# A change to a kernel

A Trainium2 kernel in raw Bass for eight cores. Each change is traced through the code before it is run; then its result is given, and at the end why.

## The reference

~~~python
import math
import jax, jax.numpy as jnp
from jax import lax
import numpy as np
D_MODEL = 1024
BATCH = 4
SEQ = 4096
DEPTH = 2
D_MIX = D_MODEL
N_MIXERS = 4
D_GROUP = D_MIX // N_MIXERS
HEADS_PER_MIXER = 4
HEAD_DIM = D_GROUP // HEADS_PER_MIXER
CHUNK = 128
CONF_KERNEL = 31
POOL_WINDOWS = (2, 4, 8, 16)
SHORT_KERNEL = 3
N_EXPERTS = 16
N_EXPERT_GROUPS = 4
EXPERTS_PER_GROUP = N_EXPERTS // N_EXPERT_GROUPS
TOP_K = 2
D_EXPERT = 512
D_IN_GMLP = 2 * D_GROUP
D_IN_CONF = 2 * D_GROUP
D_IN_POOL = D_GROUP
D_IN_SCONV = 3 * D_GROUP
D_IN = D_IN_GMLP + D_IN_CONF + D_IN_POOL + D_IN_SCONV
ALPHA = (2 * DEPTH) ** 0.25
BETA = (8 * DEPTH) ** -0.25
LN_EPS = 1e-5
RMS_EPS = 1e-6
kernel_name = "hybrid_gmlp_conformer_pool_shortconv_sharedrouter_moe"
def layer_norm(x, g, b):
    xf = x.astype(jnp.float32)
    mu = jnp.mean(xf, -1, keepdims=True)
    var = jnp.mean(jnp.square(xf - mu), -1, keepdims=True)
    y = (xf - mu) * lax.rsqrt(var + LN_EPS)
    return (y * g.astype(jnp.float32) + b.astype(jnp.float32)).astype(x.dtype)
def group_rms_norm(y, g):
    B_, S_, _ = y.shape
    yf = y.astype(jnp.float32).reshape(B_, S_, N_MIXERS, D_GROUP)
    yf = yf * lax.rsqrt(jnp.mean(jnp.square(yf), -1, keepdims=True) + RMS_EPS)
    return (yf.reshape(B_, S_, D_MIX) * g.astype(jnp.float32)).astype(y.dtype)
def causal_depthwise_conv(x, w):
    K, C = w.shape
    return lax.conv_general_dilated(
        x, w[:, None, :].astype(x.dtype), window_strides=(1,),
        padding=[(K - 1, 0)], dimension_numbers=('NWC', 'WIO', 'NWC'),
        feature_group_count=C)
def spatial_gating_mixer(z, ln_g, ln_b, w_s, b_s):
    u, v = jnp.split(z, 2, axis=-1)
    v = layer_norm(v, ln_g, ln_b)
    B_, S_, _ = v.shape
    v = v.reshape(B_, S_ // CHUNK, CHUNK, HEADS_PER_MIXER, HEAD_DIM)
    mask = jnp.tril(jnp.ones((CHUNK, CHUNK), dtype=bool))
    w = jnp.where(mask, w_s, 0).astype(v.dtype)
    s = jnp.einsum('hts,bnshd->bnthd', w, v) + b_s.T[:, :, None].astype(v.dtype)
    return u * s.reshape(B_, S_, D_GROUP)
def conformer_conv_mixer(z, dw_w, dw_b, ln_g, ln_b, pw):
    a, g = jnp.split(z, 2, axis=-1)
    h = a * jax.nn.sigmoid(g)
    h = causal_depthwise_conv(h, dw_w) + dw_b.astype(h.dtype)
    h = jax.nn.silu(layer_norm(h, ln_g, ln_b))
    return h @ pw
def multiscale_pool_mixer(z, w_grp, scale):
    B_, S_, _ = z.shape
    G = len(POOL_WINDOWS)
    zg = z.astype(jnp.float32).reshape(B_, S_, G, HEAD_DIM)
    csum = jnp.pad(jnp.cumsum(zg, axis=1), ((0, 0), (1, 0), (0, 0), (0, 0)))
    windows = jnp.array(POOL_WINDOWS, dtype=jnp.int32)
    t = jnp.arange(S_, dtype=jnp.int32)[:, None]
    lo_idx = jnp.maximum(t + 1 - windows, 0)
    window_sum = csum[:, 1:] - csum[:, lo_idx, jnp.arange(G)]
    count = jnp.minimum(t + 1, windows).astype(jnp.float32)
    pooled = (window_sum / count[None, :, :, None] - zg).astype(z.dtype)
    y = jnp.einsum('bsgd,gde->bsge', pooled, w_grp).reshape(B_, S_, D_GROUP)
    return y * scale
def short_gated_conv_mixer(z, conv_w):
    b_gate, c_gate, h = jnp.split(z, 3, axis=-1)
    return b_gate * causal_depthwise_conv(c_gate * h, conv_w)
def hybrid_mixer(x, w_in, gm_ln_g, gm_ln_b, gm_w_s, gm_b_s, cf_dw_w, cf_dw_b,
                 cf_ln_g, cf_ln_b, cf_pw, pool_w, pool_scale, sc_w, mix_norm_g, w_o):
    z = x @ w_in
    o1 = D_IN_GMLP
    o2 = o1 + D_IN_CONF
    o3 = o2 + D_IN_POOL
    z_a, z_b, z_c, z_d = z[..., :o1], z[..., o1:o2], z[..., o2:o3], z[..., o3:]
    y = jnp.concatenate([
        spatial_gating_mixer(z_a, gm_ln_g, gm_ln_b, gm_w_s, gm_b_s),
        conformer_conv_mixer(z_b, cf_dw_w, cf_dw_b, cf_ln_g, cf_ln_b, cf_pw),
        multiscale_pool_mixer(z_c, pool_w, pool_scale),
        short_gated_conv_mixer(z_d, sc_w),
    ], axis=-1)
    return group_rms_norm(y, mix_norm_g) @ w_o
def grouped_moe(x, router_w, router_b, w_gate, w_up, w_down):
    B_, S_, D = x.shape
    xt = x.reshape(-1, D)
    logits = (xt @ router_w).astype(jnp.float32)
    sel = logits + router_b.astype(jnp.float32)
    grp = sel.reshape(-1, N_EXPERT_GROUPS, EXPERTS_PER_GROUP)
    grp_score = lax.top_k(grp, TOP_K)[0].sum(-1)
    best = jnp.argmax(grp_score, axis=-1)
    in_group = (jnp.arange(N_EXPERTS) // EXPERTS_PER_GROUP)[None, :] == best[:, None]
    masked = jnp.where(in_group, sel, -jnp.inf)
    _, idx = lax.top_k(masked, TOP_K)
    gates = jax.nn.softmax(jnp.take_along_axis(logits, idx, axis=-1), axis=-1)
    dense_gates = (jax.nn.one_hot(idx, N_EXPERTS, dtype=jnp.float32) * gates[..., None]).sum(1)
    y = jnp.zeros(xt.shape, jnp.float32)
    for e in range(N_EXPERTS):
        h = jax.nn.silu(xt @ w_gate[e]) * (xt @ w_up[e])
        y = y + dense_gates[:, e:e + 1] * (h @ w_down[e]).astype(jnp.float32)
    return y.astype(x.dtype).reshape(B_, S_, D)
def setup_inputs(seed: int = 0) -> dict:
    key = jax.random.key(seed)
    ks = jax.random.split(key, 24)
    L = DEPTH
    def nrm(k, shape, scale):
        return jax.random.normal(k, shape, jnp.float32) * scale
    return {
        "x": nrm(ks[0], (BATCH, SEQ, D_MODEL), 1.0),
        "w_in": nrm(ks[1], (L, D_MODEL, D_IN), D_MODEL ** -0.5),
        "gm_ln_g": 1.0 + nrm(ks[2], (L, D_GROUP), 0.02),
        "gm_ln_b": nrm(ks[3], (L, D_GROUP), 0.02),
        "gm_w_s": nrm(ks[4], (L, HEADS_PER_MIXER, CHUNK, CHUNK), CHUNK ** -0.5),
        "gm_b_s": 1.0 + nrm(ks[5], (L, HEADS_PER_MIXER, CHUNK), 0.02),
        "cf_dw_w": nrm(ks[6], (L, CONF_KERNEL, D_GROUP), CONF_KERNEL ** -0.5),
        "cf_dw_b": nrm(ks[7], (L, D_GROUP), 0.02),
        "cf_ln_g": 1.0 + nrm(ks[8], (L, D_GROUP), 0.02),
        "cf_ln_b": nrm(ks[9], (L, D_GROUP), 0.02),
        "cf_pw": nrm(ks[10], (L, D_GROUP, D_GROUP), D_GROUP ** -0.5),
        "pool_w": nrm(ks[11], (L, len(POOL_WINDOWS), HEAD_DIM, HEAD_DIM), HEAD_DIM ** -0.5),
        "pool_scale": 1.0 + nrm(ks[12], (L, D_GROUP), 0.02),
        "sc_w": nrm(ks[13], (L, SHORT_KERNEL, D_GROUP), SHORT_KERNEL ** -0.5),
        "mix_norm_g": 1.0 + nrm(ks[14], (L, D_MIX), 0.02),
        "w_o": nrm(ks[15], (L, D_MIX, D_MODEL), BETA * D_MIX ** -0.5),
        "ln1_g": 1.0 + nrm(ks[16], (L, D_MODEL), 0.02),
        "ln1_b": nrm(ks[17], (L, D_MODEL), 0.02),
        "router_w": nrm(ks[18], (D_MODEL, N_EXPERTS), D_MODEL ** -0.5),
        "router_b": nrm(ks[19], (N_EXPERTS,), 0.01),
        "exp_w_gate": nrm(ks[20], (L, N_EXPERTS, D_MODEL, D_EXPERT), D_MODEL ** -0.5),
        "exp_w_up": nrm(ks[21], (L, N_EXPERTS, D_MODEL, D_EXPERT), D_MODEL ** -0.5),
        "exp_w_down": nrm(ks[22], (L, N_EXPERTS, D_EXPERT, D_MODEL), BETA * D_EXPERT ** -0.5),
        "ln2_g": 1.0 + nrm(ks[23], (L, D_MODEL), 0.02),
        "ln2_b": nrm(jax.random.fold_in(ks[23], 1), (L, D_MODEL), 0.02),
    }
def reference(x, w_in, gm_ln_g, gm_ln_b, gm_w_s, gm_b_s, cf_dw_w, cf_dw_b, cf_ln_g,
              cf_ln_b, cf_pw, pool_w, pool_scale, sc_w, mix_norm_g, w_o, ln1_g, ln1_b,
              router_w, router_b, exp_w_gate, exp_w_up, exp_w_down, ln2_g, ln2_b):
    for l in range(DEPTH):
        m = hybrid_mixer(x, w_in[l], gm_ln_g[l], gm_ln_b[l], gm_w_s[l], gm_b_s[l],
                         cf_dw_w[l], cf_dw_b[l], cf_ln_g[l], cf_ln_b[l], cf_pw[l],
                         pool_w[l], pool_scale[l], sc_w[l], mix_norm_g[l], w_o[l])
        x = layer_norm(ALPHA * x + m, ln1_g[l], ln1_b[l])
        f = grouped_moe(x, router_w, router_b, exp_w_gate[l], exp_w_up[l], exp_w_down[l])
        x = layer_norm(ALPHA * x + f, ln2_g[l], ln2_b[l])
    return x
~~~

## The kernel

This version passes the check below. Parts that the changes do not touch are left out, as marked.

~~~python
from contextlib import ExitStack
import numpy as np
import concourse.bass as bass
import concourse.mybir as mybir
from concourse.bass_utils import run_bass_kernel_spmd
F32 = mybir.dt.float32
BF16 = mybir.dt.bfloat16
I32 = mybir.dt.int32
ALU = mybir.AluOpType
AF = mybir.ActivationFunctionType
AX = mybir.AxisListType
_DSZ = {F32: 4, BF16: 2, I32: 4}
L = 2
D = 1024
NCORES = 8
SEQ = 4096
TM = 2048
HALO = 128
T = TM + HALO
NT = T // 128
NE = 16
DE = 512
ALPHA = float((2 * L) ** 0.25)
LN_EPS = 1e-5
RMS_EPS = 1e-6
NB = 512
MBLOCKS = [(0, 384), (384, NB), (896, NB), (1408, NB), (1920, 256)]
CAP = 352
GW = 1056
PRE = [e for e in range(NE) if e % 2 == 0 or e == 1]
CT = 3
ROWS = [128, 128, 96]
assert sum(ROWS) == CAP
NSLOT = NE * CAP
WING = [(0, 512), (512, 1024), (1024, 1280), (1280, 2048)]
NTOK = 2
NPP = 86
PP_DW = 0
PP_DWB = 62
PP_CLG = 64
PP_CLB = 66
PP_PSC = 68
PP_SCW = 70
PP_MG = 76
PP_BS = 82
class Ref:
    __slots__ = ("ap", "buf", "box")
    def __init__(self, ap, buf, box):
        self.ap = ap
        self.buf = buf
        self.box = box
    def v(self, fn):
        return Ref(fn(self.ap), self.buf, self.box)
class Buf:
    def __init__(self, handle, name, P, F, dtype):
        self.h = handle
        self.name = name
        self.P = P
        self.F = F
        self.dtype = dtype
        self.esz = _DSZ[dtype]
        self.entries = {}
        self.whole = False
    def __call__(self, f0=0, f1=None, p0=0, p1=None):
        if f1 is None:
            f1 = self.F
        if p1 is None:
            p1 = self.P
        assert 0 <= f0 < f1 <= self.F and 0 <= p0 < p1 <= self.P, (self.name, f0, f1, p0, p1)
        if self.whole:
            return Ref(self.h[p0:p1, f0:f1], self, (0, self.P, 0, self.F * self.esz))
        return Ref(self.h[p0:p1, f0:f1], self, (p0, p1, f0 * self.esz, f1 * self.esz))
class View:
    def __init__(self, buf, f0, dtype, F):
        self.b = buf
        self.off = f0 * buf.esz
        self.esz = _DSZ[dtype]
        self.F = F
        self.ap = buf.h[:, f0:f0 + F * self.esz // buf.esz].bitcast(dtype)
    def __call__(self, f0=0, f1=None, p0=0, p1=128):
        if f1 is None:
            f1 = self.F
        assert 0 <= f0 < f1 <= self.F
        if self.b.whole:
            return Ref(self.ap[p0:p1, f0:f1], self.b, (0, self.b.P, 0, self.b.F * self.b.esz))
        return Ref(self.ap[p0:p1, f0:f1], self.b, (p0, p1, self.off + f0 * self.esz, self.off + f1 * self.esz))
class Dram:
    def __init__(self, ap, name):
        self.ap = ap
        self.name = name
        self.entries = {}
    def rows(self, a, c):
        return Ref(self.ap, self, (0, 1, a, c))
def _ov(a, b):
    return a[0] < b[1] and b[0] < a[1] and a[2] < b[3] and b[2] < a[3]
def _cov(o, i):
    return o[0] <= i[0] and i[1] <= o[1] and o[2] <= i[2] and i[3] <= o[3]
TABLE_SLACK = 25.0
FLEX_SLACK = 1.5
LAT = {"pe": 0.2, "act": 0.06, "dve": 0.06, "pool": 0.1, "sp": 0.05}
def _free(rf):
    n = 1
    for d in rf.ap.shape[1:]:
        n *= d
    return n
def _cost(E, w, r):
    n = max(_free(x) for x in list(w) + list(r)) if E.name != "pe" else _free(w[0])
    if E.name == "pe":
        f = 4.0 if r[0].ap.dtype == F32 else 1.0
        return f * (max(n, 60) / 1950.0 + 0.003)
    if E.name == "act":
        return 0.19 + n * 0.00083
    if E.name == "pool":
        return 0.1 + n * 0.0022
    if len(r) == 1 and r[0].ap.dtype == BF16:
        n //= 2
    return 0.17 + n * 0.00104
def _bytes(E, w, r):
    n = 128
    for x in (list(w) + list(r)):
        if isinstance(x.buf, Dram):
            continue
        n = 128 * (x.box[3] - x.box[2])
        if x.ap.dtype == BF16 and E.name == "pool":
            n *= 2
        break
    return n
class Op:
    __slots__ = ("E", "fn", "w", "r", "dma", "cost", "lat", "preds", "succs", "npred", "prio", "ready", "fin", "tab", "alts")
    def __init__(self, E, fn, w, r, dma, cost, lat, tab=None, alts=None):
        self.E, self.fn, self.w, self.r, self.dma, self.cost, self.lat, self.tab = E, fn, w, r, dma, cost, lat, tab
        self.alts = alts
def _link(ops):
    state = {}
    tail = {}
    last = {}
    members = {}
    for n, op in enumerate(ops):
        if op.dma is not None:
            members.setdefault(op.dma[0], []).append(n)
            if op.dma[2] == 0:
                for k in members.pop(op.dma[0]):
                    last[k] = n
    for n, op in enumerate(ops):
        pre = {}
        for rf in op.r:
            for box, k, wr in state.get(id(rf.buf), ()):
                if wr and k != n and _ov(box, rf.box):
                    pre[k] = 1
        for wf in op.w:
            for box, k, wr in state.get(id(wf.buf), ()):
                if k != n and _ov(box, wf.box):
                    pre[k] = 1
        if op.dma is not None:
            key = op.dma[0]
            if key in tail:
                pre.setdefault(tail[key], 0)
            tail[key] = n
        for wf in op.w:
            lst = state.setdefault(id(wf.buf), [])
            lst[:] = [e for e in lst if not _cov(wf.box, e[0])]
            lst.append((wf.box, n, True))
        for rf in op.r:
            state.setdefault(id(rf.buf), []).append((rf.box, n, False))
        for k in list(pre):
            if pre[k] and k in last and k < last[k] < n:
                pre[last[k]] = 1
        op.preds = pre
def arrange(ops, hop=0.12, dma_gbs=270.0):
    _link(ops)
    N = len(ops)
# ... lines 172 to 180 left out
        best = 0.0
# ... lines 182 to 185 left out
    order = []
    free = {}
    pool = {}
    def homes(op):
        return [op.E.name] if op.alts is None else [E.name for E, c, l in op.alts]
# ... lines 191 to 199 left out
    done = 0
    starts = [0.0] * N
    first = {}
    while done < N:
# ... lines 204 to 240 left out
        for h in homes(op):
            pool[h].remove(n)
            first.pop(h, None)
        if op.alts is not None:
            for E, c, l in op.alts:
                if E.name == e:
                    op.E, op.cost, op.lat = E, c, l
        cost = op.cost
        if op.tab is not None and op.tab != table:
            cost += 1.28
            table = op.tab
        starts[n] = now
        free[e] = now + cost
        if op.dma is not None:
            s = max(now + cost, dma_free)
            dma_free = s + op.dma[1] / (dma_gbs * 1e3)
            fin = dma_free + op.lat
        else:
            fin = now + cost + op.lat
        op.fin = fin
        order.append(n)
        done += 1
        for s in op.succs:
            o = ops[s]
            kind = o.preds[n]
            t = fin if kind else now + cost
            if kind and o.E is not op.E:
                t += hop
            elif kind:
                t += 0.04
            if t > o.ready:
                o.ready = t
            o.npred -= 1
            if o.npred == 0:
                for h in homes(o):
                    pool[h].append(s)
                    first.pop(h, None)
    span = max(op.fin for op in ops)
    return order, starts, span
class Eng:
    def __init__(self, name, eng):
        self.name = name
        self.e = eng
        self.sem = name
        self.ticket = 0
        self.seen = {}
class Emitter:
    def __init__(self, nc, sems):
        self.nc = nc
        self.sems = sems
        self.pe = Eng("pe", nc.tensor)
        self.act = Eng("act", nc.scalar)
        self.dve = Eng("dve", nc.vector)
        self.pool = Eng("pool", nc.gpsimd)
        self.sp = Eng("sp", nc.sync)
        self.dma_count = {}
        self.n_inst = 0
        self.n_wait = 0
        self.rec = None
        self.prog = None
        self.spans = []
        self.plan = []
    def flush(self):
        ops, self.prog = self.prog, None
        order, starts, span = arrange(ops)
        self.spans.append(span)
        self.plan.append([(ops[n], starts[n]) for n in order])
        for n in order:
            o = ops[n]
            if o.dma is not None:
                self._dma(o.E, o.fn, o.dma[0], o.w, o.r, o.dma[2])
            else:
                self.op(o.E, o.fn, o.w, o.r)
    def _collect(self, E, reads, writes, is_dma):
        need = {}
        for r in reads:
            rb = r.box
            for (box, sk, w), val in r.buf.entries.items():
                if w and _ov(box, rb) and need.get(sk, 0) < val:
                    need[sk] = val
        for wr in writes:
            wb = wr.box
            for (box, sk, w), val in wr.buf.entries.items():
                if _ov(box, wb):
                    if sk == E.sem and E.name == "pe" and not is_dma:
                        continue
                    if need.get(sk, 0) < val:
                        need[sk] = val
        return need
    def _waits(self, E, need):
        for sk, val in need.items():
            if E.seen.get(sk, 0) >= val:
                continue
            E.e.wait_ge(self.sems[sk], val)
            E.seen[sk] = val
            self.n_wait += 1
    def _record(self, reads, writes, sk, val):
        for wr in writes:
            ent = wr.buf.entries
            wb = wr.box
            dead = [k for k in ent if _cov(wb, k[0])]
            for k in dead:
                del ent[k]
            ent[(wb, sk, True)] = val
        for r in reads:
            r.buf.entries[(r.box, sk, False)] = val
    def replay(self, rec):
        rec()
    def op(self, E, fn, w=(), r=(), tab=None):
        if self.rec is not None:
            self.rec.append(lambda: self.op(E, fn, w, r, tab))
            return None
        if self.prog is not None:
            if isinstance(E, tuple):
                alts = [(X, _cost(X, w, r), LAT[X.name]) for X in E]
                X, c, l = min(alts, key=lambda a: a[1])
                self.prog.append(Op(X, fn, tuple(w), tuple(r), None, c, l, tab, alts))
            else:
                self.prog.append(Op(E, fn, tuple(w), tuple(r), None, _cost(E, w, r), LAT[E.name], tab))
            return None
        if isinstance(E, tuple):
            E = E[0]
        self._waits(E, self._collect(E, r, w, False))
        ins = fn(E.e)
        E.ticket += 1
        ins.then_inc(self.sems[E.sem], 1)
        self._record(r, w, E.sem, E.ticket)
        self.n_inst += 1
        return ins
    def dma(self, E, out, in_, semkey, w=(), r=(), group_left=0, size=None):
        self._dma(E, lambda e: e.dma_start(out=out, in_=in_), semkey, w, r, group_left, size)
    def scatter(self, out, idx, in_, semkey, w=(), r=(), group_left=0, size=None):
        self._dma(self.pool, lambda e: e.indirect_dma_start(
            out=out, out_offset=bass.IndirectOffsetOnAxis(ap=idx, axis=0), in_=in_, in_offset=None),
            semkey, w, r, group_left, size)
    def gather(self, out, in_, idx, semkey, w=(), r=(), group_left=0):
        self._dma(self.pool, lambda e: e.indirect_dma_start(
            out=out, out_offset=None, in_=in_, in_offset=bass.IndirectOffsetOnAxis(ap=idx, axis=0)),
            semkey, w, r, group_left)
    def gather_add(self, out, in_, idx, semkey, w=(), r=(), group_left=0):
        self._dma(self.pool, lambda e: e.indirect_dma_start(
            out=out, out_offset=None, in_=in_, in_offset=bass.IndirectOffsetOnAxis(ap=idx, axis=0),
            compute_op=ALU.add), semkey, w, r, group_left, 128 * 8192)
    def branch_in(self, tag, bufs):
        engs = [self.pe, self.act, self.dve, self.pool, self.sp]
        saved = [(E.sem, E.ticket, dict(E.seen)) for E in engs], [(b, dict(b.entries)) for b in bufs]
        for E in engs:
            E.sem = E.name + tag
            E.ticket = 0
        return saved
    def branch_out(self, tag, saved, dkeys):
        engs = [self.pe, self.act, self.dve, self.pool, self.sp]
        for E in engs:
            for X in engs:
                if X.ticket and E.seen.get(X.sem, 0) < X.ticket:
                    E.e.wait_ge(self.sems[X.sem], X.ticket)
            for k in dkeys:
                if self.dma_count.get(k, 0) and E.seen.get(k, 0) < self.dma_count[k]:
                    E.e.wait_ge(self.sems[k], self.dma_count[k])
        for E, (sk, tk, seen) in zip(engs, saved[0]):
            E.sem, E.ticket, E.seen = sk, tk, seen
        for b, ent in saved[1]:
            b.entries = ent
    def _dma(self, E, start, semkey, w, r, group_left, size=None):
        if self.rec is not None:
            self.rec.append(lambda: self._dma(E, start, semkey, w, r, group_left, size))
            return None
        if self.prog is not None:
            self.prog.append(Op(E, start, tuple(w), tuple(r), (semkey, size or _bytes(E, w, r), group_left),
                                1.0 if E.name == "pool" else 0.1, 2.0))
            return None
        self._waits(E, self._collect(E, r, w, True))
        ins = start(E.e)
        c = self.dma_count.get(semkey, 0) + 16
        self.dma_count[semkey] = c
        ins.then_inc(self.sems[semkey], 16)
        self._record(r, w, semkey, c + 16 * group_left)
        self.n_inst += 1
        return ins
def build(n_layers=L, stop=None):
    nc = bass.Bass("TRN2", target_bir_lowering=False, dynamic_dma_scratch_size=4096)
    def din(name, shape):
        return nc.dram_tensor(name, list(shape), F32, kind="ExternalInput").ap()
    x_d = din("x", [T, D])
    ident_d = din("ident", [128, 128])
    maskT_d = din("maskT", [128, 128])
    rcfix_d = din("rcfix", [128, 32])
    invw_d = din("invw", [128, 2])
    hflag_d = din("hflag", [128, 1])
    vmask_d = din("vmask", [128, 1])
    rbb_d = din("rbb", [128, NE])
    ebase_d = din("ebase", [128, NE])
    trash_d = din("trash", [128, 2 * NT])
    pp_d = din("pp", [L, 128, NPP])
    bc3_d = din("bc3", [L, 128, 768])
    lnp_d = din("lnp", [L, 128, 4096])
    gmwT_d = din("gmwT", [L, 128, 512])
    pbd_d = din("pbd", [L, 256, 128])
    wm_d = din("wm", [L, 128, 24576])
    cf_pw_d = din("cf_pw", [L, 256, 256])
    rw_d = din("router_w", [D, NE])
    ew_d = din("exp_w", [L, NE, 128, 12288])
    out_d = nc.dram_tensor("out", [TM, D], F32, kind="ExternalOutput").ap()
    xgD = Dram(nc.dram_tensor("xg", [NSLOT + 2 * T, GW // 2], F32, kind="Internal").ap(), "xg")
    ygD = [Dram(nc.dram_tensor("yg%d" % l, [NSLOT + 1, D], F32, kind="Internal").ap(), "yg%d" % l) for l in range(L)]
    ewD = [Dram(nc.dram_tensor("ew%d" % l, [NE, 128, 12288], BF16, kind="Internal").ap(), "ew%d" % l) for l in range(L)]
    tok = [Dram(None, "tok%d" % k) for k in range(NTOK)]
    gtok = Dram(None, "gtok")
    wmD = Dram(nc.dram_tensor("wm1", [128, 24576], BF16, kind="Internal").ap(), "wm1")
    with ExitStack() as st:
        allbufs = [xgD] + ygD + ewD + tok + [gtok, wmD]
        def sb(name, F, dt=F32, P=128):
            h = st.enter_context(nc.sbuf_tensor("s_" + name, [P, F], dt))
            bf = Buf(h, name, P, F, dt)
            allbufs.append(bf)
            return bf
        def ps(name, F, dt=F32):
            h = st.enter_context(nc.psum_tensor(name, [128, F], dt))
            bf = Buf(h, name, 128, F, dt)
            bf.whole = True
            allbufs.append(bf)
            return bf
        semnames = ["pe", "act", "dve", "pool", "sp", "dx0", "dx1", "dx2", "dx3", "dx4", "dc", "dpar",
                    "dwm0", "dwm1", "dwm2", "dwm3", "dwm4", "dwn0", "dwn1", "dwn2", "dwn3", "dwn4",
                    "dwg0", "dwu0", "dwd0", "dwg1", "dwu1", "dwd1",
                    "dwgp0", "dwup0", "dwdp0", "dwgp1", "dwup1", "dwdp1", "dout", "dln2", "dcp", "dcp2", "dparp",
                    "dz", "dyz0", "dyz1", "dsc0", "dsc1", "dew0", "dew1", "dxg0", "dxg1", "dy0", "dy1", "dy2", "dy3",
                    ] + ["dg%d" % k for k in range(2 * NT)]
        for l in range(L):
            semnames += [k + "_f%d" % l for k in ("pe", "act", "dve", "pool", "sp",
                                                  "dwgp0", "dwup0", "dwdp0", "dwgp1", "dwup1", "dwdp1",
                                                  "dwn0", "dwn1", "dwn2", "dwn3", "dwn4")]
        sems = {k: st.enter_context(nc.semaphore(k)) for k in semnames}
        em = Emitter(nc, sems)
        em.prog = []
        PE, ACT, DVE, POOL, SP = em.pe, em.act, em.dve, em.pool, em.sp
        xtok = sb("xtok", NT * D)
        xy = sb("xy", 12312, BF16)
# ... lines 479 to 482 left out
        ppb = sb("ppb", NPP)
        identb = sb("identb", 128, BF16)
        maskT = sb("maskT", 128)
        ones = sb("ones", 128)
# ... lines 487 to 494 left out
        SW = NB + 30
        ZL0, CH0, TM0, AC0 = 0, 0, 2, 5
        XB0 = 7 * SW
        scr = sb("scr", 768 + 4 * D)
        scrb = sb("scrb", 1536 + 4 * GW, BF16)
        HBW = 30 + NB + 2
        hbb = sb("hbb", 2 * HBW, BF16)
        sm = sb("sm", 308)
        cry = sb("cry", 38)
        def SG(k, nb):
            return scr(k * nb, (k + 1) * nb)
        XL0 = 2600
        xrow = [[View(scrb, 1536 + t * GW, BF16, GW) for t in range(4)],
                [View(scr, XL0 + t * GW // 2, BF16, GW) for t in range(4)]]
        xrowf = [View(scrb, 1536, F32, 2 * GW), View(scr, XL0, F32, 2 * GW)]
        xbx = [View(scr, XB0 + k * D // 2, BF16, D) for k in range(2)]
        invw = lambda a=0, c=2, p0=0, p1=128: cry(34 + a, 34 + c, p0, p1)
        hflag, vmask = (lambda: cry(36, 37)), (lambda: cry(37, 38))
        cz = [cry(j * 15, j * 15 + 15) for j in range(2)]
        cc = [cry(30 + j * 2, 32 + j * 2) for j in range(2)]
        rb = sb("rb", 10 * 64)
        gov = sb("gov", NT * NE)
        gai = sb("gai", 2 * NT, I32)
        gsl = sb("gsl", 6)
        sci = sb("sci", 2 * NT, I32)
        trash = sb("trash", 2 * NT)
        ebase = sb("ebase", NE)
        mka = sb("mka", 144, BF16)
        flag = sb("flag", L, I32)
        trib = sb("trib", 128, BF16)
        onesb = sb("onesb", 128, BF16)
        xgS = [(lambda a, c, o=o: xy(o + a, o + c)) for o in (6156, 0)]
        xgG = [View(xy, o, F32, CT * 516) for o in (6156, 0)]
        xgT = [(lambda a, c, o=o: xy(o + a, o + c)) for o in (9252, 3096)]
        ybs = [(lambda a=0, c=D, p=128, k=k: scr(2 * CAP + k * D + a, 2 * CAP + k * D + c, 0, p)) for k in range(4)]
        def wmS(a=0, c=512):
            return gtmp(a, c)
        ACC = [lambda a, c, p0=0, p1=128, k=k: scr((AC0 + k) * SW + a, (AC0 + k) * SW + c, p0, p1) for k in range(2)]
        def S(i, f0=0, f1=SW, p0=0, p1=128):
            return scr(i * SW + f0, i * SW + f1, p0, p1)
        B = [ps("pb%d" % i, 512) for i in range(6)]
        pTs = [ps("pT%d" % i, 1024, BF16) for i in range(2)]
        rbank = View(pTs[0], 0, F32, 512)
        def mm(out, lhsT, rhs, start, stop):
            em.op(PE, lambda e: e.matmul(out.ap, lhsT.ap, rhs.ap, start=start, stop=stop), w=[out], r=[lhsT, rhs])
        def act(out, in_, func, bias=None, scale=None, extra_r=()):
            kw = {}
            if bias is not None:
                kw["bias"] = bias.ap if isinstance(bias, Ref) else bias
            if scale is not None:
                kw["scale"] = scale.ap if isinstance(scale, Ref) else scale
            rr = [in_] + [a for a in (bias, scale) if isinstance(a, Ref)] + list(extra_r)
            em.op(ACT, lambda e: e.activation(out=out.ap, in_=in_.ap, func=func, **kw), w=[out], r=rr,
                  tab={AF.Ln: "ln", AF.Exp: "ln", AF.Silu: "silu", AF.Tanh: "silu"}.get(func))
        def tt(E, out, a, b, op):
            em.op(E, lambda e: e.tensor_tensor(out=out.ap, in0=a.ap, in1=b.ap, op=op), w=[out], r=[a, b])
        def ts(E, out, a, s1, op0, s2=None, op1=None):
            rr = [a] + [s for s in (s1, s2) if isinstance(s, Ref)]
            a1 = s1.ap if isinstance(s1, Ref) else s1
            a2 = s2.ap if isinstance(s2, Ref) else s2
            if op1 is None:
                em.op(E, lambda e: e.tensor_scalar(out=out.ap, in0=a.ap, scalar1=a1, scalar2=None, op0=op0), w=[out], r=rr)
            else:
                em.op(E, lambda e: e.tensor_scalar(out=out.ap, in0=a.ap, scalar1=a1, scalar2=a2, op0=op0, op1=op1),
                      w=[out], r=rr)
        def stt(E, out, a, s, b, op0, op1):
            rr = [a, b] + ([s] if isinstance(s, Ref) else [])
            sv = s.ap if isinstance(s, Ref) else s
            em.op(E, lambda e: e.scalar_tensor_tensor(out=out.ap, in0=a.ap, scalar=sv, in1=b.ap, op0=op0, op1=op1),
                  w=[out], r=rr)
        def zero(rf):
            em.op(DVE, lambda e: e.memset(rf.ap, 0.0), w=[rf])
        VP, AD = (DVE, POOL), (ACT, DVE)
        def vt(out, a, b, op):
            em.op(VP, lambda e: (e.scalar_tensor_tensor(out=out.ap, in0=a.ap, scalar=1.0, in1=b.ap, op0=ALU.mult, op1=op)
                                 if e is DVE.e else e.tensor_tensor(out=out.ap, in0=a.ap, in1=b.ap, op=op)),
                  w=[out], r=[a, b])
        def cpy(E, out, in_):
            if isinstance(E, tuple):
                em.op(E, lambda e: (e.copy if e is ACT.e else e.tensor_copy)(out=out.ap, in_=in_.ap), w=[out], r=[in_])
            elif E is ACT:
                em.op(E, lambda e: e.copy(out=out.ap, in_=in_.ap), w=[out], r=[in_])
            else:
                em.op(E, lambda e: e.tensor_copy(out=out.ap, in_=in_.ap), w=[out], r=[in_])
        def powm(out, in_, n):
            act(out, in_, AF.Ln)
            act(out, out, AF.Exp, scale=-0.5)
        def xloc(t0):
            b = 0 if t0 < 384 else 1 + (t0 - 384) // NB
            return b, t0 - MBLOCKS[b][0], MBLOCKS[b][1], (b % 2) * 8 * NB
        def xT_tok(t0, n, kc):
            b, c0, nb, o = xloc(t0)
            assert c0 + n <= nb
            return xy(o + kc * nb + c0, o + kc * nb + c0 + n)
        def xtile(i, f0=0, f1=D):
            return xtok(i * D + f0, i * D + f1)
        def pipeline(items, stages):
            n, m = len(items), len(stages)
            for step in range(n + m - 1):
                for k in range(m - 1, -1, -1):
                    idx = step - k
                    if 0 <= idx < n:
                        stages[k](idx, items[idx])
        def SMT(i, a, c):
            return sm(i * 16 + a, i * 16 + c)
        def ln_stages(goff, ring0=0):
            def sA(r, i):
                for c in range(2):
                    em.op(DVE, lambda e, c=c: e.bn_stats(out=SMT(i, c * 6, c * 6 + 6).ap, in_=xtile(i, c * 512, (c + 1) * 512).ap),
                          w=[SMT(i, c * 6, c * 6 + 6)], r=[xtile(i, c * 512, (c + 1) * 512)])
                em.op(DVE, lambda e: e.bn_aggr(out=SMT(i, 12, 14).ap, in_=SMT(i, 0, 12).ap), w=[SMT(i, 12, 14)],
                      r=[SMT(i, 0, 12)])
                ts(DVE, SMT(i, 0, 1), SMT(i, 13, 14), LN_EPS, ALU.add)
            def sB(r, i):
                powm(SMT(i, 14, 15), SMT(i, 0, 1), 1)
                stt(DVE, SMT(i, 15, 16), SMT(i, 12, 13), -1.0, SMT(i, 14, 15), ALU.mult, ALU.mult)
            def sC(r, i):
                act(xtile(i), xtile(i), AF.Identity, bias=SMT(i, 15, 16), scale=SMT(i, 14, 15))
            def sD(r, i):
                tt(VP, xtile(i), xtile(i), lnp(goff, goff + D), ALU.mult)
                tt(VP, xtile(i), xtile(i), lnp(goff + D, goff + 2 * D), ALU.add)
            return [sA, sB, sC, sD]
        def xT_stages(scale0=None, alpha_after=False, pt_fixed=None, rows=None):
            rows = rows or xrow[0]
            def sE(r, i):
                xb = rows[r % len(rows)]
                if scale0 is not None and i == 0:
                    act(xb(0, D), xtile(i), AF.Identity, scale=scale0)
                elif alpha_after:
                    act(xb(0, D), xtile(i), AF.Identity, scale=1.0 / ALPHA)
                else:
                    cpy(ACT, xb(0, D), xtile(i))
            def sF(r, i):
                xb = rows[r % len(rows)]
                pT = pTs[r % 2 if pt_fixed is None else pt_fixed]
                for kc in range(8):
                    em.op(PE, lambda e, kc=kc: e.transpose(out=pT(kc * 128, (kc + 1) * 128).ap, in_=xb(kc * 128, (kc + 1) * 128).ap,
                                                    identity=identb().ap),
                          w=[pT(kc * 128, (kc + 1) * 128)], r=[xb(kc * 128, (kc + 1) * 128), identb()])
            def sG(r, i):
                pT = pTs[r % 2 if pt_fixed is None else pt_fixed]
                b, c0, nb, o = xloc(i * 128)
                dst = xy(o, o + 8 * nb).v(
                    lambda ap: ap.rearrange("p (k t) -> p k t", k=8)[:, :, c0:c0 + 128])
                src = pT().v(lambda ap: ap.rearrange("p (k t) -> p k t", k=8))
                cpy(AD, dst, src)
            return [sE, sF, sG]
        def rms_group(yf, nb, gcol, c0):
            sq, sq1 = S(TM0 + 2, 0, nb), S(TM0 + 1, 0, nb)
            act(sq, yf[0], AF.Square)
            act(sq1, yf[1], AF.Square)
            vt(sq, sq, sq1, ALU.add)
            mm(B[4](0, nb), ones(), sq, True, True)
            ve = S(TM0 + 1, 0, nb)
            ts(DVE, ve, B[4](0, nb), 1.0 / 256.0, ALU.mult, RMS_EPS, ALU.add)
            powm(ve, ve, nb)
            for j in range(2):
                stt(DVE, yT((c0 + j) * nb, (c0 + j + 1) * nb), yf[j], ppb(gcol + j, gcol + j + 1), ve, ALU.mult, ALU.mult)
        cl = [(maskT, maskT_d), (rcfix, rcfix_d), (invw, invw_d), (hflag, hflag_d), (vmask, vmask_d), (rbb, rbb_d),
              (ebase, ebase_d), (trash, trash_d)]
        for n, (bf, d) in enumerate(cl):
            em.dma(SP, bf().ap, d, "dc", w=[bf()], group_left=len(cl) - 1 - n)
        def x_in(b, after=()):
            t0, nb = MBLOCKS[b]
            for i in range(t0 // 128, (t0 + nb) // 128):
                em.dma(SP, xtile(i).ap, x_d[i * 128:(i + 1) * 128, :], "dx%d" % b, w=[xtile(i), gtok.rows(i, i + 1)], r=after,
                       group_left=(t0 + nb) // 128 - 1 - i)
        x_in(0)
        x_in(1)
        em.dma(POOL, rwb().ap.rearrange("p (k n) -> p k n", k=8), rw_d.rearrange("(k p) n -> p k n", p=128), "dcp",
               w=[rwb()])
        em.dma(POOL, identb().ap, ident_d, "dcp2", w=[identb()])
        em.op(DVE, lambda e: e.memset(ones().ap, 1.0), w=[ones()])
        em.op(DVE, lambda e: e.memset(onesb().ap, 1.0), w=[onesb()])
        tt(DVE, trib(), maskT(), identb(), ALU.subtract)
        em.op(DVE, lambda e: e.memset(gov().ap, 0.0), w=[gov()])
        for xf in xrowf:
            zero(xf(0, 2 * GW))
        WCUT = [c0 * 8 for c0, c1 in WING] + [16384, 24576]
        def load_layer_weights(l, tag="", only=None):
            for q in range(5):
                if only is not None and q not in only:
                    continue
                c0, c1 = WCUT[q], WCUT[q + 1]
                if l == 0:
                    em.dma(POOL, wbuf(c0, c1).ap, wm_d[l, :, c0:c1], "dwm%d" % q, w=[wbuf(c0, c1)])
                else:
                    em.dma(SP, wbuf(c0, c1).ap, wmD.ap[:, c0:c1], "dwn%d%s" % (q, tag), w=[wbuf(c0, c1)], r=[wmD.rows(0, 4)],
                           size=(c1 - c0) * 256)
        def load_layer_params(l):
            lst = [(SP, ppb(), pp_d[l]), (SP, bc3(), bc3_d[l]), (SP, lnp(0, 2048), lnp_d[l, :, 0:2048]), (SP, wmS(), gmwT_d[l])]
            n = len(lst)
            for k, (E, rf, d) in enumerate(lst):
                em.dma(E, rf.ap, d, "dpar", w=[rf], group_left=n - 1 - k)
            em.dma(POOL, pwb().ap.rearrange("p (k n) -> p k n", k=2),
                   cf_pw_d[l].rearrange("(k p) n -> p k n", p=128), "dparp", w=[pwb()], group_left=1)
            em.dma(POOL, pbd().ap.rearrange("p (k n) -> p k n", k=2),
                   pbd_d[l].rearrange("(k p) n -> p k n", p=128), "dparp", w=[pbd()], group_left=0)
            ts(DVE, lnp(0, 2048), lnp(0, 2048), ALPHA, ALU.mult)
            for q in range(0, 62, 16):
                m = min(16, 62 - q)
                dst = dgm(q * 128, (q + m) * 128).v(lambda ap: ap.rearrange("p (k c) -> p k c", c=128))
                idv = identb().v(lambda ap: ap.rearrange("p (o c) -> p o c", o=1).to_broadcast([128, m, 128]))
                wv_ = ppb(PP_DW + q, PP_DW + q + m).v(
                    lambda ap: ap.rearrange("p (k o) -> p k o", o=1).to_broadcast([128, m, 128]))
                tt(POOL, dst, idv, wv_, ALU.mult)
            tt(DVE, wmT().v(lambda ap: ap.rearrange("p (h t) -> p h t", h=4)),
               wmS().v(lambda ap: ap.rearrange("p (h t) -> p h t", h=4)),
               maskT().v(lambda ap: ap.rearrange("p (o t) -> p o t", o=1).to_broadcast([128, 4, 128])), ALU.mult)
        ncast = [0]
        def cast_expert(l, e, after=()):
            for h in range(2):
                k = ncast[0] % NTOK
                ncast[0] += 1
                em.dma(POOL, ewD[l].ap[e, h * 64:(h + 1) * 64, :], ew_d[l, e, h * 64:(h + 1) * 64, :], "dew%d" % k,
                       w=[ewD[l].rows(2 * e + h, 2 * e + h + 1), tok[k].rows(0, 1)], r=after, size=64 * 12288 * 6)
        def load_expert(l, e, tag=""):
            s = e % 2
            base = s * 12288
            if tag or e not in PRE:
                for q in range(3):
                    em.dma(POOL, wbuf(base + q * 4096, base + (q + 1) * 4096).ap, ew_d[l, e, :, q * 4096:(q + 1) * 4096],
                           "dw%sp%d%s" % ("gud"[q], s, tag), w=[wbuf(base + q * 4096, base + (q + 1) * 4096)])
                return
            for q in range(3):
                em.dma(SP, wbuf(base + q * 4096, base + (q + 1) * 4096).ap, ewD[l].ap[e, :, q * 4096:(q + 1) * 4096],
                       "dw%s%d%s" % ("gud"[q], s, tag), w=[wbuf(base + q * 4096, base + (q + 1) * 4096)],
                       r=[ewD[l].rows(2 * e, 2 * e + 2)], size=128 * 4096 * 2)
        load_layer_weights(0)
        load_layer_params(0)
        def X_section(b):
            t0, nb = MBLOCKS[b]
            pipeline(list(range(t0 // 128, (t0 + nb) // 128)), xT_stages(pt_fixed=0, rows=xbx))
        x_in(2, [wbuf(16384, 24576)])
        for h in range(2):
            em.dma(SP, xgD.ap[0:NSLOT, h * GW // 4:(h + 1) * GW // 4].rearrange("(j p) d -> p j d", p=128),
                   gov(0, GW // 4).ap.rearrange("p (o d) -> p o d", o=1).to_broadcast([128, NSLOT // 128, GW // 4]), "dz",
                   w=[xgD.rows(1000 * h, 1000 * h + 1000)], r=[gov(), xtile(8)], group_left=1 - h, size=NSLOT * GW)
        x_in(3, [xgD.rows(0, 2000)])
        x_in(4, [xgD.rows(0, 2000)])
        for l in range(L):
            em.dma(SP, ygD[l].ap[NSLOT:NSLOT + 1, :].rearrange("p (h d) -> p h d", h=4),
                   gov(0, 256, 0, 1).ap.rearrange("p (o d) -> p o d", o=1).to_broadcast([1, 4, 256]), "dyz%d" % l,
                   w=[ygD[l].rows(NSLOT, NSLOT + 1)], r=[gov(), xtile(NT - 1)], size=4096)
        for e in PRE:
            cast_expert(0, e, [gtok.rows(NT - 1, NT)])
        for h in range(4):
            k = ncast[0] % NTOK
            ncast[0] += 1
            em.dma(POOL, wmD.ap[h * 32:(h + 1) * 32, :], wm_d[1, h * 32:(h + 1) * 32, :], "dew%d" % k,
                   w=[wmD.rows(h, h + 1), tok[k].rows(0, 1)], r=[gtok.rows(NT - 1, NT)], size=32 * 24576 * 6)
        def win(kc, c0, c1):
            for (g0_, g1_) in WING:
                if g0_ <= c0 and c1 <= g1_:
                    o = g0_ * 8 + kc * (g1_ - g0_) - g0_
                    return wbuf(o + c0, o + c1)
        def wo(kc, c0, c1):
            return wbuf(16384 + kc * 1024 + c0, 16384 + kc * 1024 + c1)
        zrot = [0]
        def zbank():
            b = B[2 + zrot[0] % 2]
            zrot[0] += 1
            return b
        def zmm(bank, t0, nb, col0):
            for kc in range(8):
                mm(bank(0, nb), win(kc, col0, col0 + 128), xT_tok(t0, nb, kc), kc == 0, kc == 7)
        def finish_dump():
            for i in range(1, NT):
                em.dma(SP, out_d[(i - 1) * 128:i * 128, :], xtile(i).ap, "dout", r=[xtile(i)])
            SP.e.wait_ge(sems["dout"], em.dma_count["dout"])
            build.stats = (em.n_inst, em.n_wait)
        if stop == "setup":
            finish_dump()
            return nc
        def c_gather(k, i, yg):
            c = k * NT + i
            gc = gai(2 * i + k, 2 * i + k + 1)
            em.gather_add(xtile(i).ap, yg.ap, gc.ap, "dg%d" % (i + NT * k), w=[xtile(i), gtok.rows(i, i + 1)],
                          r=[yg.rows(0, NSLOT + 1), gc, xtile(i)])
        nblk = len(MBLOCKS)
        for l in range(n_layers):
            for j in range(2):
                zero(hbb(j * HBW, j * HBW + 30))
                zero(cz[j])
                zero(cc[j])
            last = (l == n_layers - 1)
            def tiles_of(b):
                t0, nb = MBLOCKS[b]
                return list(range(1 if last and b == 0 else t0 // 128, (t0 + nb) // 128))
            def G_section(b):
                t0, nb = MBLOCKS[b]
                tiles = tiles_of(b)
                GS = 272
                def g_bufs(r):
                    p = r % 2
                    p = 0
                    pUV, pS_ = B[0], B[1]
                    sl = [(lambda a, c: gtmp(a, c)), (lambda a, c: gtmp(256 + a, 256 + c)), (lambda a, c: gtmp(a, c))]
                    u_sb, vn, yg = sl[0](0, 256), sl[1](0, 256), sl[2](0, 256)
                    q = lambda a, c: sm(GS + a, GS + c)
                    vb = lambda a, c: scrb(1024 + a, 1024 + c)
                    return pUV, pS_, sl, u_sb, vn, yg, q, vb, pTs[1]
                def g0(r, i):
                    pUV = g_bufs(r)[0]
                    for kc in range(8):
                        mm(pUV(), xT_tok(i * 128, 128, kc), win(kc, 0, 512), kc == 0, kc == 7)
                def g1(r, i):
                    pUV, pS_, sl, u_sb, vn, yg, q, vb, pT = g_bufs(r)
                    cpy(AD, gtmp(0, 512), pUV(0, 512))
                def g2(r, i):
                    pUV, pS_, sl, u_sb, vn, yg, q, vb, pT = g_bufs(r)
                    em.op(DVE, lambda e: e.bn_stats(out=q(0, 6).ap, in_=vn.ap), w=[q(0, 6)], r=[vn])
                    em.op(DVE, lambda e: e.bn_aggr(out=q(6, 8).ap, in_=q(0, 6).ap), w=[q(6, 8)], r=[q(0, 6)])
                    ts(DVE, q(8, 9), q(7, 8), LN_EPS, ALU.add)
                def g3(r, i):
                    pUV, pS_, sl, u_sb, vn, yg, q, vb, pT = g_bufs(r)
                    powm(q(9, 10), q(8, 9), 1)
                def g4(r, i):
                    pUV, pS_, sl, u_sb, vn, yg, q, vb, pT = g_bufs(r)
                    ts(DVE, vn, vn, q(6, 7), ALU.subtract, q(9, 10), ALU.mult)
                    tt(DVE, vn, vn, bc3(0, 256), ALU.mult)
                    tt(DVE, vb(0, 256), vn, bc3(256, 512), ALU.add)
                def g5(r, i):
                    pUV, pS_, sl, u_sb, vn, yg, q, vb, pT = g_bufs(r)
                    for h in range(4):
                        mm(pS_(64 * h, 64 * h + 64), wmT(128 * h, 128 * h + 128), vb(64 * h, 64 * h + 64), True, True)
                def g6(r, i):
                    pUV, pS_, sl, u_sb, vn, yg, q, vb, pT = g_bufs(r)
                    for h in range(4):
                        stt(DVE, sl[2](64 * h, 64 * h + 64), pS_(64 * h, 64 * h + 64), ppb(PP_BS + h, PP_BS + h + 1),
                            sl[0](64 * h, 64 * h + 64), ALU.add, ALU.mult)
                    em.op(DVE, lambda e: e.bn_stats(out=q(10, 16).ap, in_=yg.ap), w=[q(10, 16)], r=[yg])
                    em.op(DVE, lambda e: e.bn_aggr(out=q(16, 18).ap, in_=q(10, 16).ap), w=[q(16, 18)], r=[q(10, 16)])
                    stt(DVE, q(18, 19), q(16, 17), q(16, 17), q(17, 18), ALU.mult, ALU.add)
                    ts(DVE, q(18, 19), q(18, 19), RMS_EPS, ALU.add)
                def g7(r, i):
                    pUV, pS_, sl, u_sb, vn, yg, q, vb, pT = g_bufs(r)
                    powm(q(19, 20), q(18, 19), 1)
                    stt(DVE, vb(256, 512), yg, q(19, 20), bc3(512, 768), ALU.mult, ALU.mult)
                def g8(r, i):
                    pUV, pS_, sl, u_sb, vn, yg, q, vb, pT = g_bufs(r)
                    for c in range(2):
                        em.op(PE, lambda e, c=c: e.transpose(out=pT(c * 128, (c + 1) * 128).ap,
                                                        in_=vb(256 + c * 128, 256 + (c + 1) * 128).ap,
                                                        identity=identb().ap),
                              w=[pT(c * 128, (c + 1) * 128)], r=[vb(256 + c * 128, 256 + (c + 1) * 128), identb()])
                def g9(r, i):
                    pT = g_bufs(r)[8]
                    c0 = i * 128 - t0
                    dst = yT(0, 2 * nb).v(lambda ap: ap.rearrange("p (k t) -> p k t", k=2)[:, :, c0:c0 + 128])
                    cpy(AD, dst, pT(0, 256).v(lambda ap: ap.rearrange("p (k t) -> p k t", k=2)))
# ... lines 846 to 935 left out
                def zmm_to(bank, col0):
                    zmm(bank, t0, nb, col0)
                    return bank
# ... lines 939 to 962 left out
            def O0_section(b):
                t0, nb = MBLOCKS[b]
                tiles = tiles_of(b)
                for r, i in enumerate(tiles):
                    c0 = i * 128 - t0
                    banks = (B[0], B[1]) if r % 2 == 0 else (B[2], B[3])
                    for nh in range(2):
                        for kc in range(8):
                            mm(banks[nh](), yT(kc * nb + c0, kc * nb + c0 + 128), wo(kc, nh * 512, (nh + 1) * 512),
                               kc == 0, kc == 7)
                        stt(DVE, xtile(i, nh * 512, (nh + 1) * 512), xtile(i, nh * 512, (nh + 1) * 512), ALPHA, banks[nh](),
                            ALU.mult, ALU.add)
            def A_section(b):
                tiles = tiles_of(b)
                pipeline(tiles, ln_stages(0) + xT_stages(alpha_after=True, pt_fixed=0, rows=xrow[b == nblk - 1]))
# ... lines 978 to 1000 left out
                def rmax(out, in_, f):
                    em.op(DVE, lambda e: e.reduce_max(out=out.ap, in_=in_.ap.rearrange("p (a f) -> p a f", f=f), axis=AX.X),
                          w=[out], r=[in_])
                def rsum(out, in_):
                    em.op(DVE, lambda e: e.reduce_sum(out=out.ap, in_=in_.ap.rearrange("p (a f) -> p a f", f=NE), axis=AX.X),
                          w=[out], r=[in_])
# ... lines 1007 to 1047 left out
                def gcol(q):
                    rf = xf(0, nt * GW // 2).v(
                        lambda ap: ap.rearrange("p (t c) -> p t c", t=nt)[:, :, D // 2 + q:D // 2 + q + 1])
                    rf.box = xr[0](D, GW).box[:3] + (xr[nt - 1](D, GW).box[3],)
                    return rf
# ... lines 1053 to 1091 left out
            def C_section(b):
                t0, nb = MBLOCKS[b]
                tiles = list(range(t0 // 128, (t0 + nb) // 128))
                pipeline(tiles, ln_stages(2048) + xT_stages(scale0=hflag(), pt_fixed=0, rows=xbx))
# ... lines 1096 to 1124 left out
            def x_load(e):
                s = e % 2
                em.dma(SP, xgG[s](0, 2 * 516).ap.rearrange("p (j d) -> p j d", j=2),
                       xgD.ap[e * CAP:e * CAP + 256, 0:516].rearrange("(j p) d -> p j d", p=128), "dxg%d" % s,
                       w=[xgS[s](0, 2 * 1032)], r=[xgD.rows(0, 2000)], group_left=1)
                em.dma(SP, xgG[s](2 * 516, 3 * 516, 0, 96).ap,
                       xgD.ap[e * CAP + 256:(e + 1) * CAP, 0:516], "dxg%d" % s,
                       w=[xgS[s](2 * 1032, 3 * 1032)], r=[xgD.rows(0, 2000)])
# ... lines 1133 to 1194 left out
            for E in (PE, ACT, DVE, POOL, SP):
                em._waits(E, em._collect(E, [flag(l, l + 1, 0, 1)], [], True))
            over = nc.values_load(flag(l, l + 1, 0, 1).ap, min_val=0, max_val=1,
                                  skip_runtime_bounds_check_because="the comparison that writes it gives 0 or 1")
# ... lines 1199 to 1238 left out
        def c_out(r, i):
            em.dma(SP, out_d[(i - 1) * 128:i * 128, :], xtile(i).ap, "dout", r=[xtile(i)])
        gbuf = [View(wbuf, k * 2 * D, F32, D) for k in range(12)]
        def f_gather(r, i):
            for k in range(2):
                c = k * NT + i
                g = gbuf[(r % 6) * 2 + k]
                gc = gai(2 * i + k, 2 * i + k + 1)
                em.gather(g().ap, yg.ap, gc.ap, "dg%d" % c, w=[g()], r=[yg.rows(0, NSLOT + 1), gc])
        def f_add(r, i):
            for k in range(2):
                vt(xtile(i), gbuf[(r % 6) * 2 + k](), xtile(i), ALU.add)
        pipeline(list(range(1, NT)), [f_gather, f_add] + ln_stages(2048) + [c_out])
        em.flush()
        SP.e.wait_ge(sems["dout"], em.dma_count["dout"])
        build.stats = (em.n_inst, em.n_wait)
        build.em = em
    return nc
_CACHE = {}
# ... lines 1258 to 1351 left out
~~~

## The check

Each version is built for the chip and then run in the instruction-level simulator with its race detector on. The run must end, and the outputs must be finite and agree with the reference within bounds. A version can fail by a data race, a semaphore race, a deadlock, NaN or inf, wrong values, a read of memory that it has not written, or a refusal by the build. The simulator fills memory that was never written with NaN and refuses most reads of bytes that still belong to an earlier tile.

## Change 1, to the kernel above

~~~diff
--- before.py
+++ after.py
@@ -441,14 +441,14 @@
     rw_d = din("router_w", [D, NE])
     ew_d = din("exp_w", [L, NE, 128, 12288])
     out_d = nc.dram_tensor("out", [TM, D], F32, kind="ExternalOutput").ap()
-    xgD = Dram(nc.dram_tensor("xg", [NSLOT + 2 * T, GW // 2], F32, kind="Internal").ap(), "xg")
+    xgDs = [Dram(nc.dram_tensor("xg%d" % l, [NSLOT + 2 * T, GW // 2], F32, kind="Internal").ap(), "xg%d" % l) for l in range(L)]
     ygD = [Dram(nc.dram_tensor("yg%d" % l, [NSLOT + 1, D], F32, kind="Internal").ap(), "yg%d" % l) for l in range(L)]
     ewD = [Dram(nc.dram_tensor("ew%d" % l, [NE, 128, 12288], BF16, kind="Internal").ap(), "ew%d" % l) for l in range(L)]
     tok = [Dram(None, "tok%d" % k) for k in range(NTOK)]
     gtok = Dram(None, "gtok")
     wmD = Dram(nc.dram_tensor("wm1", [128, 24576], BF16, kind="Internal").ap(), "wm1")
     with ExitStack() as st:
-        allbufs = [xgD] + ygD + ewD + tok + [gtok, wmD]
+        allbufs = xgDs + ygD + ewD + tok + [gtok, wmD]
         def sb(name, F, dt=F32, P=128):
             h = st.enter_context(nc.sbuf_tensor("s_" + name, [P, F], dt))
             bf = Buf(h, name, P, F, dt)
@@ -726,12 +726,12 @@
             t0, nb = MBLOCKS[b]
             pipeline(list(range(t0 // 128, (t0 + nb) // 128)), xT_stages(pt_fixed=0, rows=xbx))
         x_in(2, [wbuf(16384, 24576)])
-        for h in range(2):
-            em.dma(SP, xgD.ap[0:NSLOT, h * GW // 4:(h + 1) * GW // 4].rearrange("(j p) d -> p j d", p=128),
-                   gov(0, GW // 4).ap.rearrange("p (o d) -> p o d", o=1).to_broadcast([128, NSLOT // 128, GW // 4]), "dz",
-                   w=[xgD.rows(1000 * h, 1000 * h + 1000)], r=[gov(), xtile(8)], group_left=1 - h, size=NSLOT * GW)
-        x_in(3, [xgD.rows(0, 2000)])
-        x_in(4, [xgD.rows(0, 2000)])
+        for l in range(L):
+            em.dma(SP, xgDs[l].ap[0:NSLOT, D // 2:GW // 2].rearrange("(p j) d -> p j d", p=128),
+                   gov(0, 16).ap.rearrange("p (o d) -> p o d", o=1).to_broadcast([128, NSLOT // 128, 16]), "dz",
+                   w=[xgDs[l].rows(0, 1000), xgDs[l].rows(1000, 2000)], r=[gov(), xtile(8)], group_left=1 - l, size=NSLOT * 256)
+        x_in(3, [xgDs[1].rows(0, 2000)])
+        x_in(4, [xgDs[1].rows(0, 2000)])
         for l in range(L):
             em.dma(SP, ygD[l].ap[NSLOT:NSLOT + 1, :].rearrange("p (h d) -> p h d", h=4),
                    gov(0, 256, 0, 1).ap.rearrange("p (o d) -> p o d", o=1).to_broadcast([1, 4, 256]), "dyz%d" % l,
@@ -778,6 +778,7 @@
                 zero(cz[j])
                 zero(cc[j])
             last = (l == n_layers - 1)
+            xgD = xgDs[l]
             def tiles_of(b):
                 t0, nb = MBLOCKS[b]
                 return list(range(1 if last and b == 0 else t0 // 128, (t0 + nb) // 128))
~~~

### Trace

1. The hunks in order.
   - The single `xgD` becomes a list `xgDs`, one DRAM tensor per layer, `[NSLOT + 2 * T, GW // 2]` F32 each.
   - `allbufs` takes both tensors.
   - The start-up fill changes. It was two SP DMAs over columns 0:264 and 264:528 of rows 0:NSLOT. It is now one DMA per layer over columns `D // 2:GW // 2` = 512:528, with source `gov(0, 16)`, view `(p j)`, and semaphore `dz`. Each DMA records both row boxes.
   - `x_in(3)` and `x_in(4)` now depend on `xgDs[1]`.
   - Inside the layer loop, `xgD = xgDs[l]` is bound.

2. Sizes. NSLOT = 16 * 352 = 5632, T = 2176, 2 * T = 4352, and rows = 9984. A row is 528 * 4 = 2112 bytes, so each tensor is about 21 MB of DRAM. The second copy is small beside 24 GiB of HBM. SBUF and PSUM do not change.

3. Is the new fill DMA well formed? The destination is `[5632, 16]` viewed as `(p j) d` with p = 128, which gives j = 44 and shape [128, 44, 16]. The source is `gov(0, 16)`, [128, 16], broadcast to [128, 44, 16]. `gov` is NT * NE = 272 columns wide, so 0:16 is in range, and `memset(gov().ap, 0.0)` writes it earlier in program order. The read of `gov()` is declared, so SP waits for that DVE ticket. Partition is dim 0 on the SBUF side. Each run is 64 bytes, and 44 * 128 = 5632 of them over 16 engines is 352 each, far below 65,535. Both operands are F32, so SP makes no cast. This hunk is legal.

4. Do the two fills share `dz` safely? Layer 0 has `group_left=1`: c = 16, recorded value 16 + 16 = 32. Layer 1 has `group_left=0`: c = 32, recorded 32. A reader of either tensor therefore waits for `dz` at 32, which needs both DMAs complete. No intermediate value is used, and no third DMA increments `dz`. The group closes at 0, as the `members` logic in `_link` expects.

5. Do the row boxes still cover the accesses? The boxes are rows (0,1000) and (1000,2000) on each tensor. `x_load` reads `xgD.rows(0, 2000)`, which overlaps both. The scatter declarations lie in R_section, partly left out. With the same numbering and a per-layer object, they meet the same two boxes as before.

6. Does the name `xgD` resolve? It is now assigned only in the loop of `build`. The uses before the loop, in `allbufs`, the fill and `x_in(3)`/`x_in(4)`, are all renamed. `x_load` is defined inside the loop and evaluates `xgD.ap` when it is called, so layer 0 uses `xgDs[0]` and layer 1 uses `xgDs[1]`. No printed line uses it after the loop.

7. Which ordering went away? Layer 1's scatter formerly met layer 0's reads of the same tensor. It now targets a different tensor, so there is no write-after-read pair in DRAM. The dispatch data of layer 1 comes from `xtile`, updated by layer 0's `gather_add`, which itself depends on layer 0's expert outputs. Reuse of scatter semaphores stays behind that data chain in the printed dependencies.

8. Who writes the bytes that `x_load` reads? It reads rows `e * CAP` to `e * CAP + 256`, columns 0:516, then rows up to `(e + 1) * CAP`, columns 0:516. For e = 0 that is rows 0:352. For e = 7 it is rows 2464:2816, and for e = 15 it is rows 5280:5632. All 5632 slots are read across the layer.

9. The new fill writes only columns 512:528. Of the columns read, 512:516 are zero-filled and 0:512 are not. Columns 0:512 F32 are the 1024 bf16 activations. Their only remaining writer is the scatter of routed tokens.

10. Can the scatter fill every slot? Each token takes TOP_K = 2 slots, so at most 2 * 2176 = 4352 rows are scattered per layer. Some of those go to trash rows when they are masked or over capacity. Slots number 5632, so at least 5632 - 4352 = 1280 remain without activation data in each layer, whatever the routing. In layer 1 tile 0 is dropped by `tiles_of`, leaving 16 * 128 * 2 = 4096 rows at most and at least 1536 empty slots. The earlier code covered these bytes with both halves 0:264 and 264:528 of one tensor. The second tensor also loses any leftover of layer 0.

11. Could another line supply columns 0:512? `zero(xf(0, 2 * GW))` clears SBUF row buffers, not DRAM. The tensors are `kind="Internal"`, so the host gives no initial value. The printed writers of this DRAM tensor are only the fill; the scatter is in R_section. The count in step 10 bounds it at one row per assignment, so empty rows stay unwritten.

12. Where do those bytes go? The `x_load` DMA copies them to `xgG[s]`, aliased as `xgS[s]` in `xy`. Never-written memory holds NaN here, and `x_load` reads it in the empty rows. x_turn is partly left out, but the rows must be turned to put D on partitions for the expert matmuls. Under the Trainium skill's TensorE page a PE transpose is `out = in.T @ identity`. Computed as a product, NaN * 0 in one row would spread to the other tokens' columns. Whether the simulator moves values without arithmetic is not shown.

13. If the transpose keeps rows separate, is the NaN harmless? Empty-slot outputs would sit in `yg` rows that no index names, and dropped assignments can use row NSLOT, zeroed through `dyz`. The final output might then be finite. The zeroed gate column does not clean the row: NaN * 0 is NaN. Matmul, Silu and evacuation would still run on the empty slots, in every expert with spare capacity.

14. The fallback branch avoids slots only when `flag` says over capacity. The normal path runs `x_load` over every expert.

15. Weighing. The names, semaphore values, fill shape and cross-layer orders close. The lost initialisation of columns 0:512 is certain on every schedule, with at least 1280 unwritten rows in the first layer. It is met first when layer 0's `x_load` reads unwritten rows. The root is a read of unwritten DRAM. Since that memory is represented as NaN, the forecast is that NaN shows in the computation. A refusal of the read itself is the nearest alternative, and a pass would need isolation of the NaN rows and no check on intermediates.

Verdict before the run: it produces NaN or inf (chance of passing: 14 in 100).

### Result

The version produced NaN or inf.

~~~text
NonfiniteError: xg0 has 45056 nan elements, 90.95607235142118%
~~~

## Trying a fix

Steps 9 and 10 found this fault. 45056 is 88 * 512, and 90.956% of 96 * 516 = 49536, so `x_load`'s third piece met 88 unfilled rows of `xg0`. A repair must zero columns 0:512 too, in both tensors, since `xg1` has the same gap.

~~~diff
--- before.py
+++ after.py
@@ -728,7 +728,8 @@
         x_in(2, [wbuf(16384, 24576)])
         for l in range(L):
-            em.dma(SP, xgDs[l].ap[0:NSLOT, D // 2:GW // 2].rearrange("(p j) d -> p j d", p=128),
-                   gov(0, 16).ap.rearrange("p (o d) -> p o d", o=1).to_broadcast([128, NSLOT // 128, 16]), "dz",
-                   w=[xgDs[l].rows(0, 1000), xgDs[l].rows(1000, 2000)], r=[gov(), xtile(8)], group_left=1 - l, size=NSLOT * 256)
+            for h in range(2):
+                em.dma(SP, xgDs[l].ap[0:NSLOT, h * GW // 4:(h + 1) * GW // 4].rearrange("(p j) d -> p j d", p=128),
+                       gov(0, GW // 4).ap.rearrange("p (o d) -> p o d", o=1).to_broadcast([128, NSLOT // 128, GW // 4]), "dz",
+                       w=[xgDs[l].rows(1000 * h, 1000 * h + 1000)], r=[gov(), xtile(8)], group_left=3 - 2 * l - h, size=NSLOT * GW)
         x_in(3, [xgDs[1].rows(0, 2000)])
         x_in(4, [xgDs[1].rows(0, 2000)])
~~~

Columns 0:264 and 264:528 of all 5632 slots are zeroed in both tensors before any scatter. The four DMAs share `dz` with `group_left` 3, 2, 1, 0, so every record is 64 and disjoint row boxes keep one fill from waiting on another. `gov` has 272 columns, enough for 264. The remaining risk is a race in layer 1 that the NaN hid, likely in left-out scatter lines that lost their order behind layer 0's reads; the data chain should supply it. Chance of passing: 88 in 100.

The patched version passed the check.

The run confirms that filling columns 0:528 of both tensors removes the NaN, and it shows no race behind it; the patched version was not run on a chip. The patch cures the fault and keeps one tensor per layer. It gives up the narrowed fill: `x_load` reads 0:516, so two halves of 258 columns would also cover it. That the fills precede "any scatter" is a guess at left-out lines.

## Why change 1 failed

A read like `x_load`'s must find every byte written, and a scatter whose rows depend on the routing initialises no slot for certain. An `Internal` tensor has no initial value, and the rule that unwritten memory is NaN is the check's own. Before the change the two halves of the start-up fill gave every slot row its full width.

Whether a chip would be harmed is unclear and not run. Stale bytes there matter only if an empty row reaches other tokens, and the turning of the rows is left out.

The trace in hindsight. The forecast was right. Steps 9 to 11 decided it, and they hold. Step 12 calls x_turn partly left out, but no line of it is printed. The statement about trash rows in step 10 rests on left-out lines of R_section, but the bound does not need it. The spread through the transpose was left open in step 12; the NaN was already in the data read from `xg0`, so the failure did not need that spread, and it stays unsettled. The patched version passes with one tensor per layer, which agrees with steps 4 to 7: the shared semaphore, the names and the dropped cross-layer order were not the fault.

To carry over. When a clearing DMA is narrowed to some columns, compare its column range with every later read's range, and bound how many rows the data-dependent scatter can fill: here 4352 assignments cannot cover 5632 slots.
